# A change to a kernel

A Trainium2 kernel in raw Bass. Each change is traced through the code before it is run; then its result is given, and at the end why.

## The inputs

From the reference program:

~~~python
D_MODEL = 1024
BATCH = 1
SEQ = 1024
DEPTH = 1
CHUNK = 64
D_MIX = D_MODEL
SB_HEADS = 8
SB_HEAD_DIM = 64
D_SB = SB_HEADS * SB_HEAD_DIM
CONV_GROUPS = 8
D_CONV = D_MIX - D_SB
CONV_WIDTH = 3
Q_BLOCK = 128
D_IN_PROJ = 3 * D_SB + 3 * D_CONV
PEER_HEADS = 8
N_KEYS = 128
N_EXPERTS = N_KEYS * N_KEYS
D_KEY = 256
D_HALF = D_KEY // 2
TOPK_HALF = 16
TOPK = 16
TOKEN_BLOCK = 128
EPS = 1e-6
kernel_name = "hymba_stickbreak_shortconv_peer_block"
_drawn_inputs = setup_inputs
def setup_inputs(seed: int = 0) -> dict:
    key = jax.random.key(seed)
    ks = jax.random.split(key, 16)
    f32 = jnp.float32
    def gain(k, n):
        return (1.0 + 0.02 * jax.random.normal(k, (DEPTH, n))).astype(f32)
    return {
        "x": jax.random.normal(ks[0], (BATCH, SEQ, D_MODEL), f32),
        "norm1_g": gain(ks[1], D_MODEL),
        "w_in": jax.random.normal(ks[2], (DEPTH, D_MODEL, D_IN_PROJ), f32) * D_MODEL ** -0.5,
        "q_norm_g": gain(ks[3], SB_HEAD_DIM),
        "k_norm_g": gain(ks[4], SB_HEAD_DIM),
        "conv_w": jax.random.normal(ks[5], (DEPTH, CONV_WIDTH, D_CONV), f32) * CONV_WIDTH ** -0.5,
        "sb_out_g": gain(ks[6], D_SB),
        "conv_out_g": gain(ks[7], D_CONV),
        "w_out": jax.random.normal(ks[8], (DEPTH, D_MIX, D_MODEL), f32) * D_MIX ** -0.5,
        "norm2_g": gain(ks[9], D_MODEL),
        "peer_w_q": jax.random.normal(ks[10], (DEPTH, D_MODEL, PEER_HEADS * D_KEY), f32) * D_MODEL ** -0.5,
        "peer_sub_keys": jax.random.normal(ks[11], (DEPTH, 2, N_KEYS, D_HALF), f32) * D_HALF ** -0.5,
        "peer_u": jax.random.normal(ks[12], (DEPTH, N_EXPERTS, D_MODEL), f32) * D_MODEL ** -0.5,
        "peer_v": jax.random.normal(ks[13], (DEPTH, N_EXPERTS, D_MODEL), f32) * 0.5,
    }
def setup_inputs(seed=0):
    import zlib
    import numpy as np
    out = dict(_drawn_inputs(seed))
    spreads = {}
    factors = {'q_norm_g': 11.161,
     'k_norm_g': 15.521,
     'conv_out_g': 2.81,
     'sb_out_g': 5.178,
     'norm2_g': 3.55}
    for name, (base, spread) in spreads.items():
        noise = np.random.default_rng([zlib.crc32(name.encode()), seed]).standard_normal(out[name].shape)
        drawn = base * np.exp(spread * noise) if base else spread * noise
        out[name] = __import__('jax').numpy.asarray(drawn.astype(out[name].dtype))
    for name, factor in factors.items():
        out[name] = (out[name] * factor).astype(out[name].dtype)
    return out
~~~

## The kernel

This version passes the check below. Parts that the changes do not touch are left out, as marked.

~~~python
from contextlib import ExitStack
import concourse.bass as bass
from concourse import mybir
F32 = mybir.dt.float32
U32 = mybir.dt.uint32
I32 = mybir.dt.int32
ALU = mybir.AluOpType
ACT = mybir.ActivationFunctionType
AX_X = mybir.AxisListType.X
P = 128
D = 1024
S = 1024
BLOCKS = S // P
KD = D // P
HEADS = 8
DH = 64
DSB = HEADS * DH
CH = DSB // P
SCALE = DH ** -0.5
PH = 8
TOPK = 16
NKEYS = 128
PICKS = PH * TOPK
HALF = P // 2
PAIRS = PICKS // 2
QUARTERS = 4
QPICKS = PICKS // QUARTERS
SLOTS = 8
W_SLOTS = 3
X_SLOTS = 4
H_SLOTS = 2
G_SLOTS = 4
S_SLOTS = 7
MIX_LAG = 3
PIECES = 48
HELD = 5
EARLY = 32
SPARE = 6
FIRST_HELD = PIECES - HELD
FIRST_ROOM = FIRST_HELD - 6
LOAD_FROM = 8
WARM = 28
EPS = 1e-6
MASKED = -1e30
TAKEN = -3e38
MAGIC = float(0x5F3759DF)
SUPER = (1, 1, 2, 2, 2)
FIRST = [sum(SUPER[:f]) for f in range(len(SUPER))]
WHEN = [(-1, -1, 10), (6, 82, 100), (98, 222, 262), (262, 470, 514), (521, 728, 775)]
RANK_TIME = [0, 2, 4, 7, 9, 11, 14, 15, 17, 20, 25]
RANK_LEAD = 34
H2_AT = {3: 262, 5: 518, 7: 774}
PIECE_K, PIECE_V, PIECE_CONV, PIECE_OUT, PIECE_PEER = 4, 8, 12, 24, 32
C_G1, C_CONV, C_GCV, C_GSB, C_GQ, C_GK, C_G2, C_END = 0, 8, 20, 24, 28, 29, 30, 38
def super_of(b):
    return max(f for f in range(len(SUPER)) if FIRST[f] <= b)
def heads_at_once(b):
    return max(1, min(HEADS, S // (P * (b + 1)) // 2 * 2))
def passes(b):
    return HEADS // heads_at_once(b)
PASS0 = [sum(passes(b) for b in range(b0)) for b0 in range(BLOCKS + 1)]
def home(f, j):
    if j >= FIRST_HELD:
        return "held", j - FIRST_HELD
    if f == 0:
        return ("early", j % (2 * SLOTS)) if j < EARLY else ("stream", 0)
    if f == 1 and j < SPARE:
        return "spare", j
    if j >= FIRST_ROOM:
        kind, room = divmod(j - FIRST_ROOM, 3)
        if f <= room + 1:
            return ("vals", "keys")[kind], room + 1
    return "stream", 0
STREAM = [(f, j) for f in range(len(SUPER)) for j in range(PIECES) if home(f, j)[0] == "stream"]
PLACED = ([(0, j) for j in range(FIRST_HELD, PIECES)] + [(1, j) for j in range(SPARE)]
          + [(1, j) for j in range(FIRST_ROOM, FIRST_HELD)])
def piece_at(n, j):
    if n == 2 and PIECE_OUT <= j < PIECE_PEER:
        return PIECE_OUT + (0, 1, 4, 5, 2, 3, 6, 7)[j - PIECE_OUT]
    return j
def front_steps(f):
    n, blocks = SUPER[f], range(FIRST[f], FIRST[f] + SUPER[f])
    piece = 2.2 * n
    def w(*pieces):
        return [(piece, ("w", j)) for j in pieces]
    def pause(ticks):
        return 0.0, ("pause", ticks)
# ... lines 88 to 133 left out
        for half in range(2):
# ... lines 135 to 137 left out
    main += [(4.0, ("h2_root", blocks[0])), (2.0, ("h2", blocks[0]))]
    main += [(0.0, ("h2_copy", blocks[0]))] if f else []
    lag, peers = (1 if f == 0 else 2), []
    for j in range(PIECES - PIECE_PEER + lag):
        if j < PIECES - PIECE_PEER:
            peers += w(PIECE_PEER + j)
        if f == 0 and j % 4 == 0 and j:
            peers.insert(len(peers) - 1, (0.5, ("part", j - lag)))
            peers.insert(len(peers) - 1, (1.0, ("key_scores", j // 4 - 1)))
        elif j >= lag:
            peers += [(0.5, ("part", j - lag))]
            if (j - lag) % 4 == 3:
                peers += [(1.0, ("key_scores", (j - lag) // 4))]
    if f:
        split = 1 + max(k for k, (_, step) in enumerate(peers) if step == ("key_scores", 0))
        return main + peers[:split], peers[split:]
    ends = [1 + k for k, (_, step) in enumerate(peers) if step[0] == "key_scores"]
    first, early = rank_steps(0, 0), 1 + max(k for k, (_, step) in enumerate(peers) if step == ("w", PIECE_PEER + 10))
    gate = 1 + max(k for k, (_, step) in enumerate(peers) if step == ("w", PIECE_PEER + 9))
    return (main + peers[:ends[0]] + [(0.0, ("h2_copy", 0))] + first[:6] + peers[ends[0]:gate] + first[6:7]
            + peers[gate:early] + first[7:]), peers[early:]
def rank_steps(b, q):
    names = [("rank", 0), ("rank", 1), ("rank", 2), ("combine", 0), ("combine", 1), ("combine", 2), ("gate",),
             ("look_up", 0), ("look_up", 1), ("look_up", 2), ("turn_picks",)]
    return [(1.0, (name, b, q, *part)) for name, *part in names]
# ... lines 163 to 179 left out
        for (_, step), k in zip(rank_steps(b, q), RANK_TIME):
# ... lines 181 to 184 left out
STEPS = timetable()
TICKS = BLOCKS * PICKS
END = TICKS + 2 + MIX_LAG
def scored(b, q):
    f = super_of(b)
    return 4 * FIRST[f] + q * SUPER[f] + (b - FIRST[f]) + 1
def nth(b, q):
    return QUARTERS * b + q + 1
def score_slot(b, q):
    return 3 + q if b % 2 else q % 3
def score_slot_before(b, q):
    if b % 2:
        return nth(b - 2, q) if b > 1 else 0
    if q == 3:
        return nth(b, 0)
    return nth(b - 2, 3 if q == 0 else q) if b else 0
def build(nc, x, wstream, chan, keys, norm2_g, table, out):
    with ExitStack() as ctx:
        def sb(name, shape, dt=F32):
            return ctx.enter_context(nc.sbuf_tensor(name, shape, dt))
        def ps(name, shape):
            return ctx.enter_context(nc.psum_tensor(name, shape, F32))
        def sem(name):
            return ctx.enter_context(nc.semaphore(name))
# ... lines 209 to 215 left out
        hT = sb("hT", [P, KD, 2 * P])
        g2_all = sb("g2_all", [P, D])
        rb = sb("rb", [P, S])
        rc = sb("rc", [P, S])
# ... lines 220 to 227 left out
        scores = sb("scores", [P, S_SLOTS, 512])
# ... lines 229 to 235 left out
        ones = sb("ones", [P, 1])
        chan_sb = sb("chan_sb", [P, C_END])
        iota_f = sb("iota_f", [P, TOPK])
        top_v = sb("top_v", [P, 4, TOPK])
        top_i = sb("top_i", [P, 4, TOPK], U32)
# ... lines 241 to 259 left out
        invh = sb("invh", [P, 2])
        dots = sb("dots", [P, SLOTS])
# ... lines 262 to 268 left out
        pz = ps("pz", [P, S])
        pt = ps("pt", [P, S])
        po = ps("po", [P, 512])
        small = ps("small", [P, 512])
        pick_cols, sum_cols = small[:, 0:64], small[:, 64:66]
        bank_a, bank_b, bank_c, bank_d = pz[:, 0:512], pz[:, 512:1024], pt[:, 0:512], pt[:, 512:1024]
# ... lines 275 to 292 left out
        h_turned = sem("h_turned")
        hT_ready = sem("hT_ready")
# ... lines 295 to 315 left out
        sbT_ready = sem("sbT_ready")
        added = sem("added")
        x_turned = sem("x_turned")
        h2T_ready = sem("h2T_ready")
        h2_squared = sem("h2_squared")
        invh_ready = sem("invh_ready")
        pq_ready = sem("pq_ready")
        s_part = sem("s_part")
        s_ready = sem("s_ready")
        s_ranked = sem("s_ranked")
        idx_ready = sem("idx_ready")
        idx_turned = sem("idx_turned")
        idx_kept = sem("idx_kept")
        sum_kept = sem("sum_kept")
        gate_arg = sem("gate_arg")
        gate_exp = sem("gate_exp")
        h2_ready = sem("h2_ready")
        h2_copied = sem("h2_copied")
        uv_in = [sem(f"uv_in{i}") for i in range(SLOTS)]
# ... lines 335 to 341 left out
        own_v = sem("own_v")
        def wait(eng, s, value):
            if value > 0:
                eng.wait_ge(s, value)
        def grid(ap, n):
            return ap.rearrange("p (a b) -> p a b", a=n)
        def spread(ap, n):
            return ap.unsqueeze(2).to_broadcast([ap.shape[0], ap.shape[1], n])
        def heads_of(b, p):
            m, n = heads_at_once(b), P * (b + 1)
            return [(h, 0 if m == 1 else (h % 2) * 512 + (h % m) // 2 * n) for h in range(p * m, (p + 1) * m)]
        def weights(f, j):
            kind, at = home(f, j)
            if kind == "keys":
                return kT[:, :, 2 * P * at:2 * P * (at + 1)]
            if kind == "vals":
                return vals_sb[:, 2 * at:2 * at + 2, :].rearrange("p t d -> p (t d)")
            if kind == "held":
                return w_held[:, at, :]
            if kind == "early":
                return ring[:, at // 2, at % 2 * 1024:(at % 2 + 1) * 1024]
            if kind == "spare":
                return (scores[:, 3:5, :].rearrange("p s d -> p (s d)"), scores[:, 5:7, :].rearrange("p s d -> p (s d)"),
                        h2r[:, 1, 0, :], h2r[:, 1, 1, :], xs[:, 2, :], xs[:, 3, :])[at]
            return w_ring[:, STREAM.index((f, j)) % W_SLOTS, :]
        def conv_banks(n, c):
            return (po[:], bank_a, bank_b) if n == 2 and c % 2 == 0 else (po[:], bank_c, bank_d)
        def sticks(b, p):
            f = super_of(b)
            return (rb, rc) if SUPER[f] == 1 or (PASS0[b] + p - PASS0[FIRST[f]]) % 2 == 0 else spare
        def span(ap, b):
            m, n = heads_at_once(b), P * (b + 1)
            return ap[:, 0:n] if m == 1 else grid(ap[:], 2)[:, :, 0:m // 2 * n]
        def by_head(ap, b, lo, hi):
            m, n = heads_at_once(b), P * (b + 1)
            if m == 1:
                return ap[:, lo:n + hi]
            return grid(ap[:], 2)[:, :, 0:m // 2 * n].rearrange("p k (a n) -> p k a n", n=n)[:, :, :, lo:n + hi]
        def raw(i):
            return (rd[:], cvT[:].rearrange("p c t -> p (c t)"))[i]
        def place(t):
            b, q, r, i = t // PICKS, t % PICKS // QPICKS, t % QPICKS // 2, t % 2
            return b, q, i, r
        def finish_tick(b):
            return PICKS * (b + 1) + 1
        block = ctx.enter_context(nc.Block())
        @block.sync
        def _(sp):
            def source(f, j):
                here = wstream[piece_at(SUPER[f], j)]
                return here.rearrange("p (c d) -> p c d", c=CH) if home(f, j)[0] == "keys" else here
            def piece(m):
                if m >= W_SLOTS:
                    f, j = STREAM[m - W_SLOTS]
                    sp.wait_ge(piece_done, f * PIECES + j + 1)
                f, j = STREAM[m]
                sp.dma_start(weights(f, j), source(f, j)).then_inc(w_in[m % W_SLOTS], 16)
            def early_piece(j):
                wait(sp, piece_done, j - 2 * SLOTS + 1)
                sp.dma_start(weights(0, j), source(0, j)).then_inc(early_in[j % (2 * SLOTS)], 16)
            def placed_piece(f, j):
                landed = {"held": held_in, "spare": spare_in, "vals": room_in, "keys": room_in}[home(f, j)[0]]
                sp.dma_start(weights(f, j), source(f, j)).then_inc(landed, 16)
            def load_x(b):
                if b >= X_SLOTS:
                    sp.wait_ge(y_out[b % X_SLOTS], 16 * (b // X_SLOTS))
                sp.dma_start(xs[:, b % X_SLOTS, :], x[b * P:(b + 1) * P, :]).then_inc(x_in[b % 2], 16)
            def store(b):
                for half in range(1 + (b == BLOCKS - 1)):
                    cols = slice(512 * half, D if b < BLOCKS - 1 else 512 * half + 512)
                    sp.wait_ge(acc_free, b + 1 + half)
                    sp.dma_start(out[b * P:(b + 1) * P, cols], xs[:, b % X_SLOTS, cols]).then_inc(y_out[b % X_SLOTS], 16)
            def front(f, name, *args):
                if name == "w":
                    j = args[0]
                    if home(f, j)[0] == "stream" and STREAM.index((f, j)) + W_SLOTS < len(STREAM):
                        piece(STREAM.index((f, j)) + W_SLOTS)
                    if f == 0 and j + 2 * SLOTS < EARLY:
                        early_piece(j + 2 * SLOTS)
                    if f == 0 and 0 <= j - LOAD_FROM < len(PLACED):
                        placed_piece(*PLACED[j - LOAD_FROM])
                    if f == 0 and 0 <= j - EARLY + 2 * W_SLOTS < W_SLOTS:
                        piece(j - EARLY + 2 * W_SLOTS)
                    if f == 0 and j == PIECE_PEER:
                        load_x(1)
                    if f == 1 and j == SPARE + 2:
                        sp.wait_ge(piece_done, PIECES + SPARE)
                        for b in range(2, X_SLOTS):
                            load_x(b)
            for b in range(SUPER[0]):
                load_x(b)
            sp.dma_start(chan_sb[:], chan).then_inc(chan_in, 16)
            for j in range(2 * SLOTS):
                early_piece(j)
# ... lines 436 to 448 left out
        def _(pool):
# ... lines 450 to 452 left out
            nc.gpsimd.affine_select(out=ident[:], in_=ident[:], compare_op=ALU.not_equal, fill=1.0, base=0,
                                    pattern=[[-1, P]], channel_multiplier=1).then_inc(ident_set, 1)
            nc.gpsimd.memset(ones[:], 1.0).then_inc(ones_set, 1)
            nc.gpsimd.memset(band[:], 0.0).then_inc(cleared, 1)
            pool.wait_ge(cleared, 2)
# ... lines 458 to 466 left out
            for t in range(TICKS):
# ... lines 468 to 470 left out
                if t % 2 == 0:
                    wait(pool, pair_done, (t - SLOTS) // 2 + 1)
                nc.gpsimd.indirect_dma_start(
                    out=ring[:, t % SLOTS, :], out_offset=None, in_=table,
# ... lines 475 to 477 left out
        def _(pe):
            def turn(dst, src, tiles):
                for t in range(tiles):
                    mm = nc.tensor.transpose(dst[:, t * P:(t + 1) * P], src[:, t * P:(t + 1) * P], ident[:])
                return mm
            def by_rows(w, o, left, k0, first, last):
                for k in range(2):
                    mm = nc.tensor.matmul(o, left(k0 + k), w[:, k * 512:(k + 1) * 512],
                                          start=first and k == 0, stop=last and k == 1)
                return mm
            def by_columns(w, o, n):
                for k in range(KD):
                    left = w[:, k // 2, k % 2 * P:(k % 2 + 1) * P] if len(w.shape) == 3 else w[:, k * P:(k + 1) * P]
                    mm = nc.tensor.matmul(o, left, hT[:, k, 0:n * P],
                                          start=(k == 0), stop=(k == KD - 1))
                return mm
            def key_scores(f, j):
                n, c = SUPER[f], j % 4
                pe.wait_ge(pq_ready, 16 * f + j - PIECE_PEER + 1)
                if c == 0:
                    wait(pe, s_ready, 4 * FIRST[f] + (j - PIECE_PEER) // 4 * n)
                for i in range(n):
                    mm = nc.tensor.matmul((bank_a, bank_b)[i][:, c * P:(c + 1) * P],
                                          pq[:, c * 256 + i * P:c * 256 + (i + 1) * P],
                                          keysT[:, (c % 2) * NKEYS:(c % 2 + 1) * NKEYS], start=True, stop=True)
                mm.then_inc(s_part, 1)
            def product(f, j):
                n, b0 = SUPER[f], FIRST[f]
                kind, at = home(f, j)
                if kind == "stream":
                    m = STREAM.index((f, j))
                    pe.wait_ge(w_in[m % W_SLOTS], 16 * (m // W_SLOTS + 1))
                elif kind == "early":
                    pe.wait_ge(early_in[at], 16 * (j // (2 * SLOTS) + 1))
                elif kind == "held":
                    pe.wait_ge(held_in, 16 * HELD)
                elif kind == "spare":
                    pe.wait_ge(spare_in, 16 * SPARE)
                else:
                    pe.wait_ge(room_in, 16 * (FIRST_HELD - FIRST_ROOM))
                w = weights(f, j)
                if j < PIECE_CONV:
                    if j == 0:
                        pe.wait_ge(hT_ready, b0 + n)
                        wait(pe, s_ready, 4 * b0)
                    if j == PIECE_V and n == 2:
                        pe.wait_ge(q_kept, f + 1)
                    banks = ((bank_a, bank_b), (bank_c, bank_d), (po[:], bank_a))[j // 4]
                    for i in range(n):
                        mm = by_rows(w, banks[i], lambda k: hT[:, k, i * P:(i + 1) * P], 2 * (j % 4),
                                     j % 4 == 0, j % 4 == 3)
                elif j < PIECE_OUT:
                    c, i = (j - PIECE_CONV) // 3, (j - PIECE_CONV) % 3
                    if j == PIECE_CONV:
                        pe.wait_ge(v_kept, b0 + n)
                    if j == (PIECE_CONV + 1 if n == 1 else PIECE_CONV + 4):
                        pe.wait_ge(qkT_ready, 2 * (b0 + n))
                    if n == 1:
                        wait(pe, (xc_kept, u_ready, cv_ready)[i], 4 * f + c)
                    elif i == 0:
                        wait(pe, xc_kept, 4 * f + c)
                    elif c > 1:
                        pe.wait_ge((u_ready, cv_ready)[i - 1], 4 * f + c - 1)
                    mm = by_columns(w, conv_banks(n, c)[i][:, 0:n * P], n)
                elif j < PIECE_PEER:
                    piece = piece_at(n, j) - PIECE_OUT
                    part, half, k = piece // 4, piece % 4 // 2, piece % 2
                    if j == PIECE_OUT:
                        pe.wait_ge(cvT_ready, 4 * (f + 1))
                        pe.wait_ge(beta_ready, PASS0[b0 + n])
                    if part == 1 and half == 0 and k == 0:
                        pe.wait_ge(sbT_ready, b0 + n)
                    if n == 2 and half == 1 and k == 0:
                        pe.wait_ge(added, 4 * b0 + 2 + 2 * part)
                    for i in range(n):
                        o = ((bank_a, bank_b), (bank_c, bank_d))[part][half if n == 1 else i]
                        src = (lambda c: cvT[:, c, i * P:(i + 1) * P], lambda c: qT[:, i, c, :])[part]
                        mm = by_rows(w, o, src, 2 * k, k == 0, k == 1)
                else:
                    if j == PIECE_PEER:
                        pe.wait_ge(h2T_ready, 2 * (b0 + n))
                    wait(pe, pq_ready, 16 * f + j - PIECE_PEER - 2)
                    mm = by_columns(w, (bank_c, bank_d, po[:])[j % 3][:, 0:n * P], n)
                mm.then_inc(piece_done, 1)
            def front(f, name, *args):
                n, b0 = SUPER[f], FIRST[f]
                b = args[0] if args else 0
                i = b - b0
                if name == "h":
                    pe.wait_ge(h_ready, b + 1)
                    wait(pe, hT_ready, b0)
                    if i:
                        wait(pe, s_ready, 4 * b0)
                    turn((pt, pz)[i], (rb, rc)[i], KD).then_inc(h_turned, 1)
                if name == "w":
                    j = args[0]
                    product(f, j)
                if name == "part":
                    key_scores(f, PIECE_PEER + args[0])
                if name == "qk_turn":
                    pe.wait_ge(qk_norm, b + 1)
                    pe.wait_ge(k_kept, f + 1)
                    wait(pe, qkT_ready, 2 * b)
                    turn(pt, (rb, rc)[i], 8).then_inc(qk_turned, 1)
                if name == "conv_sum":
                    pe.wait_ge(cvT_ready, 4 * f + 4)
                    small_bank("sums")
                    for t in range(n):
                        for c in range(CH):
                            mm = nc.tensor.matmul(sum_cols[:, t:t + 1],
                                                  squares[:, c * 256 + t * P:c * 256 + (t + 1) * P], ones[:],
                                                  start=(c == 0), stop=(c == CH - 1))
                    mm.then_inc(cv_ss, 1)
                if name == "scores":
                    p, keys_n = args[1], P * (b + 1)
                    pe.wait_ge(qkT_ready, 2 * b + 2)
                    pe.wait_ge(v_kept, b0 + n)
                    if n == 2:
                        pe.wait_ge(cv_ready, 4 * f + CH - 1)
                    wait(pe, beta_ready, PASS0[b] + p)
                    for half in range(2 if b == 0 else 0):
                        nc.tensor.matmul(grid(pz[:, half * 512:(half + 1) * 512], 4), ident[:],
                                         band[:].unsqueeze(1).to_broadcast([P, 4, P]), start=True, stop=False)
                    for h, o in heads_of(b, p):
# ... lines 602 to 610 left out
                        mm = nc.tensor.matmul(pz[:, o + keys_n - P:o + keys_n], ident[:], band[:],
                                              start=False, stop=True)
                    mm.then_inc(z_psum, 1)
                if name == "turn":
                    p = args[1]
                    pe.wait_ge(a_ready, PASS0[b] + p + 1)
                    wait(pe, aT_ready, PASS0[b] + p)
                    if p == 0:
                        pe.wait_ge(cv_ready, 4 * f + CH)
                    here = sticks(b, p)[0]
                    for h, o in heads_of(b, p):
                        mm = turn(pt[:, o:o + P * (b + 1)], here[:, o:o + P * (b + 1)], b + 1)
                    mm.then_inc(a_turned, 1)
                if name == "values":
                    p = args[1]
                    pe.wait_ge(aT_ready, PASS0[b] + p + 1)
                    if p == 0:
                        wait(pe, sbT_ready, b)
                        pe.wait_ge(cv_ready, 4 * f + 4)
                    for h, o in heads_of(b, p):
# ... lines 631 to 658 left out
            def small_bank(what):
                wait(pe, idx_kept, small_uses["picks"])
                wait(pe, sum_kept, small_uses["sums"])
                small_uses[what] += 1
            def mix(p):
                if p % PAIRS == 0:
                    wait(pe, acc_free, p // PAIRS)
                pe.wait_ge(wmask_ready, p + 1)
                for half in range(2):
                    for i in range(2):
                        slot = (2 * p + i) % SLOTS
                        mm = nc.tensor.matmul(acc[HALF * i:HALF * i + HALF, half * 512:(half + 1) * 512],
                                              wmask[:, slot, :],
                                              ring[:, slot, D + half * 512:D + (half + 1) * 512],
                                              start=(p % PAIRS == 0), stop=(p % PAIRS == PAIRS - 1))
                mm.then_inc(pair_done, 1)
# ... lines 675 to 688 left out
        def _(act):
            copy = ACT.Copy
            def front(f, name, *args):
# ... lines 692 to 709 left out
                if name == "w" and args[0] == PIECE_CONV - 1:
                    act.wait_ge(piece_done, f * PIECES + PIECE_CONV)
                    for t in range(n):
                        nc.scalar.activation(vals_sb[:, b0 + t, :], (po[:], bank_a)[t], copy).then_inc(v_kept, 1)
                if name == "qk_square":
                    act.wait_ge(k_kept, f + 1)
                    nc.scalar.activation((rc, rb)[i][:], raw(i), ACT.Square).then_inc(qk_sq, 1)
                if name == "qk_turn":
                    act.wait_ge(qk_turned, b + 1)
                    nc.scalar.activation(qT[:, i, :, :], grid(bank_c, CH), copy,
                                         scale=chan_sb[:, C_GQ:C_GQ + 1]).then_inc(qkT_ready, 1)
                    nc.scalar.activation(kT[:, :, b * P:(b + 1) * P], grid(bank_d, CH), copy,
                                         scale=chan_sb[:, C_GK:C_GK + 1]).then_inc(qkT_ready, 1)
                if name == "w" and PIECE_CONV <= args[0] < PIECE_OUT and args[0] % 3 == 0:
                    c = (args[0] - PIECE_CONV) // 3
                    act.wait_ge(piece_done, f * PIECES + args[0] + 1)
                    wait(act, u_ready, 4 * f + c)
                    nc.scalar.activation(xc_sb[:, 0:n * P], po[:, 0:n * P], copy).then_inc(xc_kept, 1)
                if name == "conv":
                    c = args[0]
                    act.wait_ge(cv_ready, 4 * f + c + 1)
                    wait(act, s_part, 16 * f)
                    nc.scalar.activation(squares[:, c * 256:c * 256 + n * P], cv_raw[:, 0:n * P], ACT.Square)
                    nc.scalar.activation(cvT[:, c, 0:n * P], cv_raw[:, 0:n * P], copy,
                                         scale=chan_sb[:, C_GCV + c:C_GCV + c + 1]).then_inc(cvT_ready, 1)
                if name == "scores":
                    p = args[1]
                    act.wait_ge(z_psum, PASS0[b] + p + 1)
                    act.wait_ge(qk_turned, b0 + n)
                    first = PASS0[b] + p - (n - 1)
                    wait(act, a_turned, max(first, PASS0[b0]))
                    stay, leave = sticks(b, p)
                    nc.scalar.activation(span(leave, b), span(pz, b), ACT.Sigmoid, scale=-SCALE)
                    nc.scalar.activation(span(stay, b), span(pz, b), ACT.Sigmoid, scale=SCALE).then_inc(beta_ready, 1)
                if name == "turn":
                    p = args[1]
                    act.wait_ge(a_turned, PASS0[b] + p + 1)
                    wait(act, av_done, PASS0[b] + p)
                    if p == 0:
                        act.wait_ge(cv_ss, f + 1)
                    nc.scalar.activation(span(rd, b), span(pt, b), copy).then_inc(aT_ready, 1)
                if name == "sb_turn":
                    act.wait_ge(av_done, PASS0[b + 1])
                    wait(act, sb_summed, b)
                    nc.scalar.activation(sb_sq, po[:], ACT.Square).then_inc(sb_squared, 1)
                if name == "w" and args[0] >= PIECE_PEER:
                    j = args[0] - PIECE_PEER
                    act.wait_ge(piece_done, f * PIECES + args[0] + 1)
                    if j == 0:
                        act.wait_ge(sbT_ready, b0 + n)
                    if j >= 4:
                        act.wait_ge(s_part, 16 * f + j - 3)
                    nc.scalar.activation(pq[:, j % 4 * 256:j % 4 * 256 + n * P],
                                         (bank_c, bank_d, po[:])[args[0] % 3][:, 0:n * P], copy).then_inc(pq_ready, 1)
                if name == "key_scores":
                    q = args[0]
                    act.wait_ge(s_part, 16 * f + 4 * q + 4)
                    for t in range(n):
                        act.wait_ge(invh_ready, f + 1)
                        wait(act, s_ranked, score_slot_before(b0 + t, q))
                        nc.scalar.activation(scores[:, score_slot(b0 + t, q), :], (bank_a, bank_b)[t], copy,
                                             scale=invh[:, t:t + 1]).then_inc(s_ready, 1)
                    if f == 0 and q == 0:
                        nc.scalar.activation(dots[:, 1:2], ones[:], ACT.Exp)
                if name == "h2_square":
                    act.wait_ge(added, 4 * b0 + 4 * n)
                    nc.scalar.activation((rc, rb)[i][:], xs[:, b % X_SLOTS, :], ACT.Square,
                                         accum_out=ssh[:, i:i + 1]).then_inc(h2_squared, 1)
                if name == "h2_copy":
                    act.wait_ge(h2_ready, b + 1)
                    h = h2r[:, b % H_SLOTS, :, :]
                    nc.scalar.activation(h[HALF:P, 0, :], h[0:HALF, 0, :], copy)
                    nc.scalar.activation(h[0:HALF, 1, :], h[HALF:P, 1, :], copy).then_inc(h2_copied, 1)
                if name == "gate":
                    act.wait_ge(gate_arg, nth(b, args[1]))
                    g = turn_src[:, :, TOPK:2 * TOPK]
                    nc.scalar.activation(g, g, ACT.Exp).then_inc(gate_exp, 1)
            def gate_mask(p):
                if 2 * p % QPICKS == 0:
                    b, q, _, _ = place(2 * p)
                    act.wait_ge(idx_kept, nth(b, q))
                for t in (2 * p, 2 * p + 1):
                    b, q, i, r = place(t)
                    a = nc.scalar.activation(gmask[:, t % G_SLOTS, :], stack[:], copy,
                                             scale=gate_t[:, q, i, r:r + 1])
                a.then_inc(gmask_ready, 1)
            def weigh(p):
                lo = 2 * p % SLOTS
                act.wait_ge(dots_done, p + 1)
                nc.scalar.activation(dots[:, lo:lo + 2], dots[:, lo:lo + 2], ACT.Gelu).then_inc(gelu_done, 1)
                act.wait_ge(gmask_ready, p + 1)
                act.wait_ge(gelu_done, p + 1)
                for t in (2 * p, 2 * p + 1):
                    slot = t % SLOTS
                    a = nc.scalar.activation(wmask[:, slot, :], gmask[:, t % G_SLOTS, :], copy,
                                             scale=dots[:, slot:slot + 1])
                a.then_inc(wmask_ready, 1)
# ... lines 807 to 820 left out
        def _(dve):
            V = nc.vector
            count = {"here": 0}
            def step(ins):
                ins.then_inc(own_v, 1)
                count["here"] += 1
            def settle():
                dve.wait_ge(own_v, count["here"])
            def inverse_root(o, sums, n, scale, done=None):
                a, t = rs_a[:, 0:n], rs_t[:, 0:n]
                step(V.tensor_scalar(a, sums, scale, EPS, ALU.mult, ALU.add))
                settle()
                step(V.tensor_scalar(o.bitcast(I32), a.bitcast(I32), 1, None, ALU.logical_shift_right))
                settle()
                step(V.tensor_scalar(o.bitcast(I32), o.bitcast(I32), -1.0, MAGIC, ALU.mult, ALU.add))
                settle()
                for i in range(3):
                    step(V.tensor_tensor(t, o, o, ALU.mult))
                    settle()
                    step(V.scalar_tensor_tensor(t, t, -0.5, a, ALU.mult, ALU.mult))
                    settle()
                    last = V.scalar_tensor_tensor(o, t, 1.5, o, ALU.add, ALU.mult)
                    if i == 2 and done is not None:
                        last.then_inc(done, 1)
                    else:
                        step(last)
                        settle()
            def stick(b, p):
                dve.wait_ge(beta_ready, PASS0[b] + p + 1)
                n = P * (b + 1)
                stay, leave = sticks(b, p)
                for h, o in heads_of(b, p):
                    back = leave[:, o:o + n][:, ::-1]
                    step(V.tensor_tensor_scan(back, back, back, 1.0, ALU.mult, ALU.bypass))
                settle()
                a = by_head(stay, b, 0, -1)
                V.tensor_tensor(a, a, by_head(leave, b, 1, 0), ALU.mult).then_inc(a_ready, 1)
            def rank(b, q, part):
                here = lambda c: scores[:, score_slot(b, q), c * NKEYS:(c + 1) * NKEYS]
                if part == 0:
                    dve.wait_ge(s_ready, scored(b, q))
                if part < 2:
                    mine = (2 * part, 2 * part + 1)
                    for c in mine:
                        step(V.max(top_v[:, c, 0:8], here(c)))
                    settle()
                    for c in mine:
                        step(V.max_index(top_i[:, c, 0:8], top_v[:, c, 0:8], here(c)))
                    settle()
                    for c in mine:
                        step(V.match_replace(here(c), top_v[:, c, 0:8], here(c), TAKEN))
                    return
                settle()
                for c in range(4):
                    step(V.max(top_v[:, c, 8:16], here(c)))
                settle()
                for c in range(4):
                    last = V.max_index(top_i[:, c, 8:16], top_v[:, c, 8:16], here(c))
                    if c < 3:
                        step(last)
                last.then_inc(s_ranked, 1)
            def combine(b, q, part):
                here = lambda c: pairs[:, c * 256:(c + 1) * 256]
                best = lambda c, lo: sum_v[:, c, lo:lo + 8]
                if part < 2:
                    c = part
                    if c == 0:
                        dve.wait_ge(s_ranked, nth(b, q))
                        first = top_v[:, 0:4:2, :].unsqueeze(3).to_broadcast([P, 2, TOPK, TOPK])
                        second = top_v[:, 1:4:2, :].unsqueeze(2).to_broadcast([P, 2, TOPK, TOPK])
                        step(V.tensor_tensor(pairs[:, 0:512].rearrange("p (h i j) -> p h i j", h=2, i=TOPK), first,
                                             second, ALU.add))
                        settle()
                    step(V.max(best(c, 0), here(c)))
                    settle()
                    step(V.max_index(sum_p[:, c, 0:8], best(c, 0), here(c)))
                    settle()
                    step(V.match_replace(here(c), best(c, 0), here(c), TAKEN))
                    return
                settle()
                for c in range(2):
                    step(V.max(best(c, 8), here(c)))
                settle()
                for c in range(2):
                    step(V.max_index(sum_p[:, c, 8:16], best(c, 8), here(c)))
                settle()
            def look_up(b, q, part):
                hot = pairs[:].rearrange("p (c k a) -> p c k a", c=4, k=TOPK)
                if part == 0:
# ... lines 910 to 932 left out
                V.scalar_tensor_tensor(turn_src[:, :, 0:TOPK], sel[:, :, 0, :], float(NKEYS), sel[:, :, 1, :],
                                       ALU.mult, ALU.add).then_inc(idx_ready, 1)
            def front(f, name, *args):
                n, b0 = SUPER[f], FIRST[f]
                b = args[0] if args else 0
                i = b - b0
                if name == "root1":
                    dve.wait_ge(x_squared, b0 + n)
                    inverse_root(inv1[:, 0:n], ss1[:, 0:n], n, 1.0 / D, done=norm1)
                if name == "hT":
                    dve.wait_ge(h_turned, b + 1)
                    V.tensor_tensor(hT[:, :, i * P:(i + 1) * P], grid((pt, pz)[i][:], KD),
                                    spread(chan_sb[:, C_G1:C_G1 + KD], P), ALU.mult).then_inc(hT_ready, 1)
                if name == "qk_root":
                    for t in range(n):
                        dve.wait_ge(qk_sq, b0 + t + 1)
                        step(V.tensor_reduce(ss[:, t * 16:(t + 1) * 16], grid((rc, rb)[t][:], 2 * HEADS), AX_X, ALU.add))
                    settle()
                    inverse_root(invqk[:, 0:n * 16], ss[:, 0:n * 16], n * 16, 1.0 / DH)
                if name == "qk_scale":
                    V.tensor_tensor(grid((rb, rc)[i][:], 2 * HEADS), grid(raw(i), 2 * HEADS),
                                    spread(invqk[:, i * 16:(i + 1) * 16], DH), ALU.mult).then_inc(qk_norm, 1)
                if name == "conv":
                    c, wide = args[0], n * P
# ... lines 957 to 959 left out
                    dve.wait_ge(piece_done, f * PIECES + PIECE_CONV + 3 * c + 2)
                    V.tensor_tensor(uT[:, 2:wide + 2], conv_banks(n, c)[1][:, 0:wide], xc_sb[:, 0:wide], ALU.mult).then_inc(u_ready, 1)
                    dve.wait_ge(u_ready, 4 * f + c + 1)
                    settle()
# ... lines 964 to 970 left out
                    dve.wait_ge(piece_done, f * PIECES + PIECE_CONV + 3 * c + 3)
                    wait(dve, cvT_ready, 4 * f + c)
                    V.tensor_tensor(cv_raw[:, 0:wide], conv_banks(n, c)[2][:, 0:wide], taps[:, 0:wide], ALU.mult).then_inc(cv_ready, 1)
                if name == "conv_sum":
                    dve.wait_ge(cv_ss, f + 1)
# ... lines 976 to 978 left out
                if name == "sb_turn":
                    dve.wait_ge(sb_squared, b + 1)
                    V.tensor_tensor(qT[:, i, :, :], grid(po[:], CH), spread(chan_sb[:, C_GSB:C_GSB + CH], P),
                                    ALU.mult).then_inc(sbT_ready, 1)
                if name == "sb_sum":
                    dve.wait_ge(sb_summed, b + 1)
# ... lines 985 to 1037 left out
            def dot(t):
                b, _, i, _ = place(t)
                if t % PICKS == 0:
                    dve.wait_ge(h2_copied, b + 1)
                dve.wait_ge(uv_in[t % SLOTS], 16 * (t // SLOTS + 1))
                u = ring[:, t % SLOTS, 0:D]
                d = V.tensor_tensor_reduce(u, u, h2r[:, b % H_SLOTS, i, :], 1.0, 0.0, ALU.mult, ALU.add,
                                           dots[:, t % SLOTS:t % SLOTS + 1])
                if i == 1:
                    d.then_inc(dots_done, 1)
            def finish(b):
                dve.wait_ge(pair_done, (b + 1) * PAIRS)
                for half in range(1 + (b == BLOCKS - 1)):
                    cols = slice(512 * half, D if b < BLOCKS - 1 else 512 * half + 512)
                    row = xs[:, b % X_SLOTS, cols]
                    V.tensor_tensor(row, acc[:, cols], row, ALU.add).then_inc(acc_free, 1)
# ... lines 1054 to 1069 left out
def kernel(x, norm1_g, w_in, q_norm_g, k_norm_g, conv_w, sb_out_g, conv_out_g, w_out, norm2_g, peer_w_q,
# ... lines 1071 to 1074 left out
    def by_rows(w):
        n = w.shape[1] // 512
        w = w.reshape(4, 2, P, n, 512).transpose(3, 0, 2, 1, 4)
        return w.reshape(4 * n, P, 1024)
    def by_columns(w):
        n = w.shape[1] // P
        return w.reshape(KD, P, n, P).transpose(2, 1, 0, 3).reshape(n, P, 1024)
    def conv_first(pieces):
        return pieces.reshape(2, 2, 2, P, 1024)[:, ::-1].transpose(1, 0, 2, 3, 4).reshape(8, P, 1024)
# ... lines 1084 to 1087 left out
    part = [a["w_in"][:, i * DSB:(i + 1) * DSB] for i in range(6)]
# ... lines 1089 to 1103 left out
    ins = [nc.dram_tensor(k, v.shape, F32, kind="ExternalInput").ap() for k, v in arrays.items()]
    out = nc.dram_tensor("y_out_dram", (S, D), F32, kind="ExternalOutput").ap()
# ... lines 1106 to 1109 left out
~~~

## The check

Each version is built for the chip and then run in the instruction-level simulator with its race detector on. The run must end, and the outputs must be finite and agree with the reference within bounds. A version can fail by a data race, a semaphore race, a deadlock, NaN or inf, wrong values, a read of memory that it has not written, or a refusal by the build. The simulator fills memory that was never written with NaN and refuses most reads of bytes that still belong to an earlier tile. The race detector takes semaphore waits and drains, with what follows from them, as order. Queue order serves between TensorE's matmuls and transposes, except in the row-tile case below; on another engine it does not order a compute instruction's write after an earlier compute instruction's read, whatever the distance. It also counts as data races, when nothing orders them, two engines on one PSUM bank and 32-partition quadrant, reads included; two matmuls from different row tiles of one tiling mode into one bank and quadrant; and two Pool instructions in which different Q7 cores both read or both write the same 16 partitions, the cores being counted from each operand's start partition. A wait on an engine's compute instruction covers its earlier compute instructions. Most reads of SBUF or PSUM bytes last written under another tensor's name are refused, padding included.

## Change 1, to the kernel above

~~~diff
--- before.py
+++ after.py
@@ -144,6 +144,9 @@
         if f == 0 and j % 4 == 0 and j:
             peers.insert(len(peers) - 1, (0.5, ("part", j - lag)))
             peers.insert(len(peers) - 1, (1.0, ("key_scores", j // 4 - 1)))
+        elif f == 0 and j == 2:
+            peers.insert(len(peers) - 1, (0.5, ("part", j - lag)))
+            peers.insert(len(peers) - 1, (0.0, ("key_scores_half",)))
         elif j >= lag:
             peers += [(0.5, ("part", j - lag))]
             if (j - lag) % 4 == 3:
@@ -322,6 +325,7 @@
         pq_ready = sem("pq_ready")
         s_part = sem("s_part")
         s_ready = sem("s_ready")
+        s_half = sem("s_half")
         s_ranked = sem("s_ranked")
         idx_ready = sem("idx_ready")
         idx_turned = sem("idx_turned")
@@ -485,8 +489,10 @@
                     mm = nc.tensor.matmul(o, left(k0 + k), w[:, k * 512:(k + 1) * 512],
                                           start=first and k == 0, stop=last and k == 1)
                 return mm
-            def by_columns(w, o, n):
+            def by_columns(w, o, n, half_turned=0):
                 for k in range(KD):
+                    if half_turned and k % 4 == 0:
+                        pe.wait_ge(h2T_ready, half_turned + k // 4)
                     left = w[:, k // 2, k % 2 * P:(k % 2 + 1) * P] if len(w.shape) == 3 else w[:, k * P:(k + 1) * P]
                     mm = nc.tensor.matmul(o, left, hT[:, k, 0:n * P],
                                           start=(k == 0), stop=(k == KD - 1))
@@ -497,7 +503,8 @@
                 if c == 0:
                     wait(pe, s_ready, 4 * FIRST[f] + (j - PIECE_PEER) // 4 * n)
                 for i in range(n):
-                    mm = nc.tensor.matmul((bank_a, bank_b)[i][:, c * P:(c + 1) * P],
+                    o = bank_b if f == 0 and j < PIECE_PEER + 4 and c > 1 else (bank_a, bank_b)[i]
+                    mm = nc.tensor.matmul(o[:, c * P:(c + 1) * P],
                                           pq[:, c * 256 + i * P:c * 256 + (i + 1) * P],
                                           keysT[:, (c % 2) * NKEYS:(c % 2 + 1) * NKEYS], start=True, stop=True)
                 mm.then_inc(s_part, 1)
@@ -517,8 +524,9 @@
                     pe.wait_ge(room_in, 16 * (FIRST_HELD - FIRST_ROOM))
                 w = weights(f, j)
                 if j < PIECE_CONV:
+                    if j in (0, 2):
+                        pe.wait_ge(hT_ready, 2 * (b0 + n) - (1 - j // 2))
                     if j == 0:
-                        pe.wait_ge(hT_ready, b0 + n)
                         wait(pe, s_ready, 4 * b0)
                     if j == PIECE_V and n == 2:
                         pe.wait_ge(q_kept, f + 1)
@@ -554,10 +562,9 @@
                         src = (lambda c: cvT[:, c, i * P:(i + 1) * P], lambda c: qT[:, i, c, :])[part]
                         mm = by_rows(w, o, src, 2 * k, k == 0, k == 1)
                 else:
-                    if j == PIECE_PEER:
-                        pe.wait_ge(h2T_ready, 2 * (b0 + n))
                     wait(pe, pq_ready, 16 * f + j - PIECE_PEER - 2)
-                    mm = by_columns(w, (bank_c, bank_d, po[:])[j % 3][:, 0:n * P], n)
+                    mm = by_columns(w, (bank_c, bank_d, po[:])[j % 3][:, 0:n * P], n,
+                                    2 * (b0 + n) - 1 if j == PIECE_PEER else 0)
                 mm.then_inc(piece_done, 1)
             def front(f, name, *args):
                 n, b0 = SUPER[f], FIRST[f]
@@ -565,10 +572,12 @@
                 i = b - b0
                 if name == "h":
                     pe.wait_ge(h_ready, b + 1)
-                    wait(pe, hT_ready, b0)
+                    wait(pe, hT_ready, 2 * b0)
                     if i:
                         wait(pe, s_ready, 4 * b0)
-                    turn((pt, pz)[i], (rb, rc)[i], KD).then_inc(h_turned, 1)
+                    for half in range(2):
+                        cols = slice(512 * half, 512 * half + 512)
+                        turn((pt, pz)[i][:, cols], (rb, rc)[i][:, cols], KD // 2).then_inc(h_turned, 1)
                 if name == "w":
                     j = args[0]
                     product(f, j)
@@ -761,7 +770,17 @@
                         act.wait_ge(s_part, 16 * f + j - 3)
                     nc.scalar.activation(pq[:, j % 4 * 256:j % 4 * 256 + n * P],
                                          (bank_c, bank_d, po[:])[args[0] % 3][:, 0:n * P], copy).then_inc(pq_ready, 1)
-                if name == "key_scores":
+                if name == "key_scores_half":
+                    act.wait_ge(s_part, 2)
+                    act.wait_ge(invh_ready, 1)
+                    nc.scalar.activation(scores[:, score_slot(0, 0), 0:256], bank_a[:, 0:256], copy,
+                                         scale=invh[:, 0:1]).then_inc(s_half, 1)
+                if f == 0 and name == "key_scores" and args[0] == 0:
+                    act.wait_ge(s_part, 4)
+                    nc.scalar.activation(scores[:, score_slot(0, 0), 256:512], bank_b[:, 256:512], copy,
+                                         scale=invh[:, 0:1]).then_inc(s_ready, 1)
+                    nc.scalar.activation(dots[:, 1:2], ones[:], ACT.Exp)
+                elif name == "key_scores":
                     q = args[0]
                     act.wait_ge(s_part, 16 * f + 4 * q + 4)
                     for t in range(n):
@@ -769,8 +788,6 @@
                         wait(act, s_ranked, score_slot_before(b0 + t, q))
                         nc.scalar.activation(scores[:, score_slot(b0 + t, q), :], (bank_a, bank_b)[t], copy,
                                              scale=invh[:, t:t + 1]).then_inc(s_ready, 1)
-                    if f == 0 and q == 0:
-                        nc.scalar.activation(dots[:, 1:2], ones[:], ACT.Exp)
                 if name == "h2_square":
                     act.wait_ge(added, 4 * b0 + 4 * n)
                     nc.scalar.activation((rc, rb)[i][:], xs[:, b % X_SLOTS, :], ACT.Square,
@@ -857,10 +874,13 @@
                 V.tensor_tensor(a, a, by_head(leave, b, 1, 0), ALU.mult).then_inc(a_ready, 1)
             def rank(b, q, part):
                 here = lambda c: scores[:, score_slot(b, q), c * NKEYS:(c + 1) * NKEYS]
-                if part == 0:
+                first = b == q == 0
+                mine = ((0, 1), (2, 3), () if first else range(4))[part]
+                if part == 0 and first:
+                    dve.wait_ge(s_half, 1)
+                elif part == first:
                     dve.wait_ge(s_ready, scored(b, q))
                 if part < 2:
-                    mine = (2 * part, 2 * part + 1)
                     for c in mine:
                         step(V.max(top_v[:, c, 0:8], here(c)))
                     settle()
@@ -869,16 +889,17 @@
                     settle()
                     for c in mine:
                         step(V.match_replace(here(c), top_v[:, c, 0:8], here(c), TAKEN))
-                    return
-                settle()
-                for c in range(4):
-                    step(V.max(top_v[:, c, 8:16], here(c)))
-                settle()
-                for c in range(4):
-                    last = V.max_index(top_i[:, c, 8:16], top_v[:, c, 8:16], here(c))
-                    if c < 3:
-                        step(last)
-                last.then_inc(s_ranked, 1)
+                if part == 2 or first:
+                    settle()
+                    for c in mine:
+                        step(V.max(top_v[:, c, 8:16], here(c)))
+                    settle()
+                    for c in mine:
+                        last = V.max_index(top_i[:, c, 8:16], top_v[:, c, 8:16], here(c))
+                        if c < 3:
+                            step(last)
+                        else:
+                            last.then_inc(s_ranked, 1)
             def combine(b, q, part):
                 here = lambda c: pairs[:, c * 256:(c + 1) * 256]
                 best = lambda c, lo: sum_v[:, c, lo:lo + 8]
@@ -940,9 +961,12 @@
                     dve.wait_ge(x_squared, b0 + n)
                     inverse_root(inv1[:, 0:n], ss1[:, 0:n], n, 1.0 / D, done=norm1)
                 if name == "hT":
-                    dve.wait_ge(h_turned, b + 1)
-                    V.tensor_tensor(hT[:, :, i * P:(i + 1) * P], grid((pt, pz)[i][:], KD),
-                                    spread(chan_sb[:, C_G1:C_G1 + KD], P), ALU.mult).then_inc(hT_ready, 1)
+                    for half in range(2):
+                        k = slice(4 * half, 4 * half + 4)
+                        dve.wait_ge(h_turned, 2 * b + half + 1)
+                        V.tensor_tensor(hT[:, k, i * P:(i + 1) * P], grid((pt, pz)[i][:, 512 * half:512 * half + 512], 4),
+                                        spread(chan_sb[:, C_G1 + 4 * half:C_G1 + 4 * half + 4], P),
+                                        ALU.mult).then_inc(hT_ready, 1)
                 if name == "qk_root":
                     for t in range(n):
                         dve.wait_ge(qk_sq, b0 + t + 1)
~~~

### Trace

**Step 1. The diff, hunk by hunk.**
- front_steps: for f = 0, j = 2, `part 1` and a new step `key_scores_half` go in front of `w 34`.
- New semaphore `s_half`.
- `by_columns` gets `half_turned`, with waits on `h2T_ready` at k = 0 and k = 4.
- PE `key_scores`: parts 2 and 3 of f = 0 write bank_b instead of bank_a.
- `product`: `hT_ready` is waited for at j = 0 (one short of full) and at j = 2 (full).
- `product`, peer pieces: the full `h2T_ready` wait moves into `by_columns`.
- PE `h`: two half transposes, each incrementing `h_turned`; the `hT_ready` wait is doubled.
- ACT: first scores are copied in two halves, columns 0:256 from bank_a and 256:512 from bank_b of slot 0; the Exp warm-up moves.
- DVE `rank`: a special path for b = q = 0.
- DVE `hT`: two halves per block, two increments of `hT_ready`.

**Step 2. Order of the first peer steps.** With lag = 1 the list becomes w32, w33, part 0, part 1, key_scores_half, w34, w35, part 2, part 3, key_scores 0, w36. Can this cycle? PE part 1 waits `pq_ready` ≥ 2, which ACT raises after w33. ACT's half step waits `s_part` ≥ 2, which PE raises before w34. `invh_ready` ≥ 1 follows `h2_root`, placed earlier in the list. No engine waits on a later step of its own. `ends` compares `step[0] == "key_scores"`, so the new name is not counted. How `timetable` places the steps is left out.

**Step 3. Banks of the first scores.** Parts 0 and 1 write bank_a[0:256]; parts 2 and 3 write bank_b[256:512]. ACT reads bank_a after `s_part` 2, when PE's remaining score writes go to bank_b, so no bank is shared. ACT reads bank_b after `s_part` 4. Part 4 rewrites bank_a only after `s_ready` ≥ 0 + 1·1 = 1; that increment comes from the later ACT copy and covers the earlier one. Is bank_b free at part 2? Its out-projection result was consumed before h2 was turned, and PE has passed the full `h2T_ready` inside w32. The access is ordered, as far as the printed counts show.

**Step 4. Rank.** For b = q = 0, `first` is True. Part 0: `mine` = (0, 1), wait `s_half` 1, columns 0:256 only. Part 1: `part == first` is 1 == True, so wait `s_ready` ≥ scored(0,0) = 1, `mine` = (2, 3). Each part runs the second max after `settle()`, whose own_v count covers the `match_replace` results. c = 3 increments `s_ranked` exactly once. Part 2 has `mine` = () and does nothing. For every other rank, `part == first` holds at part 0, parts 0 and 1 skip the last block, and part 2 covers all four c with one increment. Counts agree with `nth`.

**Step 5. The ACT branch.** The first `if` catches f = 0, q = 0; the `elif` keeps the rest. `key_scores_half` has no args, and `args[0]` is tested only after the name. Slot 0 has no prior user: score_slot_before(0,0) = 0. Both writes are fp32 PSUM to SBUF, which ScalarE may do. `invh[:, 0:1]` is guarded by `invh_ready` in the half step, and the second copy follows it on ACT.

**Step 6. Peer products.** At j = 32, k = 0 waits 2(b0+n) − 1 and k = 4 waits 2(b0+n). For f = 0 these are 1 and 2; for f = 2, with b0 = 2 and n = 2, they are 7 and 8. Which half each `h2T_ready` increment stands for is left out (DVE lines 985 to 1037); two per block matches halves. The output bank is 32 % 3 = 2, po, which is not part of pt or pz, so a DVE read of a turned second half there would not meet it. w33, into bank_c, comes after the full count in PE's queue.

**Step 7. Counts of hT halves.** Block b raises `h_turned` and `hT_ready` to 2b+1 and 2b+2. DVE waits 2b + half + 1. PE `h` waits 2·b0. For f = 2, product j = 0 waits 2·4 − 1 = 7 and j = 2 waits 8. Pieces 0 and 1 read hT rows k = 0..3, and pieces 2 and 3 read k = 4..7. At 7, block 2 is entirely converted, and block 3 has k = 0..3. The SBUF operand is therefore ready on each read. Uses in omitted lines cannot be checked.

**Step 8. Does the lower wait also protect the PSUM banks?** It replaced a full wait that had covered both operand and bank.
- n = 1: turned h sits in pt (bank_c, bank_d). Product j = 0 writes only banks[0][0] = bank_a. DVE's unfinished second half reads bank_d. Distinct banks, closed.
- n = 2, i = 1: `(pt, pz)[i]` is pz, so half 0 is read from pz[:, 0:512] = bank_a and half 1 from pz[:, 512:1024] = bank_b.
- Product j = 0 uses `banks = ((bank_a, bank_b), ...)[0]` with `for i in range(n)`. The i = 1 matmul writes bank_b, all 128 partitions, 512 columns, start=True.

For f = 2, `hT_ready` = 7 proves that bank_a was read but not bank_b. Increment 8 is the one that ends DVE's read of bank_b, and PE asks for it only at j = 2, after pieces 0 and 1 have both written bank_b.

**Step 9. Does another wait supply the order?** At j = 0 PE also waits for the weight DMA and `s_ready` ≥ 4·b0 = 8, an earlier ACT copy of scores. Neither follows DVE's second hT half. PE's own queue places the transpose before the matmul but says nothing about DVE's reading. A `mix` wait on `wmask_ready` depends on DVE's `dots_done`, and could cover the read if several ticks lay between `hT` and `w 0`; that placement is in the omitted part of front_steps and timetable. With mixes lagging by MIX_LAG = 3 ticks, steps close together would get no such cover. The same pattern repeats for f = 3 (wait 11, needed 12) and f = 4 (15, needed 16).

**Step 10. Consequence.** The Trainium skill's PSUM page says that a TensorE write and a VectorE read in one bank and quadrant at once raise a collision, and that the guard must be by bank × quadrant. Here it is also the same bytes: the matmul may overwrite turned h before DVE has converted it. The detector need only find the pair unordered.

**Step 11. Weighing.** The first-score split, rank path and peer wait close as far as the printed lines show. The open fault is bank_b in products 0 and 1 of the two-block groups, first at f = 2: PE's write against DVE's read of pz[:, 512:1024]. A data race is the forecast, the remaining doubt being incidental order from the unseen timetable.

Verdict before the run: it fails with a data race (chance of passing: 14 in 100).

### Result

The version failed with a data race.

~~~text
PsumBankConflict: PSUM bank conflict (core 0): PE WRITE(pz) and the earlier DVE READ(pz) both use PSUM bank 3, partitions 0-31, and nothing orders them: the earlier instruction is DVE instruction #663 and engine PE is only synchronized with DVE instructions through #662.
Prior Instruction I-16639 : DVE TensorTensor wait:S[h_turned]>=8 out=[dt.float32@hT_set+1152:[[2048, 128], [256, 4], [1, 128]]] in=[dt.float32@pz_set+512:[[1024, 128], [1, 512]], dt.float32@chan_sb_set+4:[[38, 128], [1, 4], [0, 128]]] op=AluOpType.mult  update:S[hT_ready]++1
Current Instruction I-5423 :  PE Matmult out=[dt.float32@pz_set+512:[[1024, 128], [1, 512]]] in=[dt.float32@w_ring_set:[[3072, 128], [1, 512]], dt.float32@hT_set+128:[[2048, 128], [1, 128]]] start_tensor_calc=True stop_tensor_calc=False tile_size=(128, 128) tile_position=(0, 0) 
~~~

## Trying a fix

Step 8 found this fault: DVE #663, waiting `h_turned` ≥ 8, is block 3's second half, reading `pz` from column 512 (bank_b). PE's `hT_ready` ≥ 7 reaches only #662. The i = 1 product needs count 8 at j = 0, for every two-block group.

~~~diff
--- before.py
+++ after.py
@@ -533,4 +533,6 @@
                     banks = ((bank_a, bank_b), (bank_c, bank_d), (po[:], bank_a))[j // 4]
                     for i in range(n):
+                        if j == 0 and i:
+                            pe.wait_ge(hT_ready, 2 * (b0 + n))
                         mm = by_rows(w, banks[i], lambda k: hT[:, k, i * P:(i + 1) * P], 2 * (j % 4),
                                      j % 4 == 0, j % 4 == 3)
~~~

The wait stands before the first write of bank_b and asks for 8, 12 and 16 at f = 2, 3 and 4, ending DVE's read. The i = 0 product still starts at the lower count, on bank_a, whose read that count covers. DVE's second half needs only transposes already queued on PE, so no cycle arises. The remaining risk is left-out users of the doubled `h_turned` and `hT_ready`, or of the halves behind `h2T_ready`. Chance of passing: 83 in 100.

The patched version passed the check.

The patch cures the fault: PE now waits for DVE's read before its first write to bank_b. The passing run confirms this for the three two-block groups, whose full counts are 8, 12 and 16 (the count 8 named before the patch is that of f = 2 alone); the patched version was not run on a chip. Because PE takes its queue in order, the patch gives up, in the two-block groups, the early start of piece 0's i = 1 product and of both products of piece 1. Piece 0's i = 0 product keeps its early start, and so do the one-block groups. For the two-block groups the j = 2 wait is now redundant but harmless.

## Why change 1 failed

A chip could be harmed too (not run). The deciding rule is the guard by bank and quadrant on the Trainium skill's PSUM page: a TensorE write at the same time as a VectorE read there is a hardware error that can return wrong data. Before the change, `hT_ready` ≥ b0 + n protected these lines, since each block raised it once, after its whole read.

The trace in hindsight. Step 8 decided it, and it holds. The first run settles step 9's doubt about incidental order from the left-out timetable: for the first two-block group nothing orders the pair. The patched version, with only one wait added, supports the closures in steps 3 to 6, though no run tested those hunks alone; the meaning of the `h2T_ready` halves, which step 6 marked as left out, is still not printed.

To carry over. When a wait on a PSUM evacuation is lowered so that a matmul can start on the first half of its operand, check also which bank each matmul of the loop writes, for every group size, and whether the unfinished half may still be being read from the same quadrants of that bank, with no other wait to order the two.
